# A change to a kernel

A Trainium2 kernel in raw Bass for eight cores. Each change is traced through the code before it is run; then its result is given, and at the end why.

## The inputs

From the reference program:

~~~python
D_MODEL = 1024
BATCH = 1
SEQ = 1024
DEPTH = 1
CHUNK = 64
MIX_WIDTH = D_MODEL
HG_HEADS = 4
HG_DK = 128
HG_DV = 128
HG_WIDTH = HG_HEADS * HG_DV
SW_HEADS = 8
SW_KV_HEADS = 2
SW_GROUP = SW_HEADS // SW_KV_HEADS
SW_HEAD_DIM = 64
SW_WIDTH = SW_HEADS * SW_HEAD_DIM
SW_WINDOW = 128
SW_WIN_CHUNKS = SW_WINDOW // CHUNK
IN_SIZES = (HG_HEADS * HG_DK, HG_HEADS * HG_DK, HG_WIDTH, HG_WIDTH,
            SW_WIDTH, SW_KV_HEADS * SW_HEAD_DIM, SW_KV_HEADS * SW_HEAD_DIM)
IN_OFFS = tuple(int(v) for v in np.cumsum((0,) + IN_SIZES))
IN_COLS = IN_OFFS[-1]
PEER_HEADS = 8
PEER_NKEYS = 128
PEER_NEXP = PEER_NKEYS * PEER_NKEYS
PEER_DKEY = 256
PEER_HALF = PEER_DKEY // 2
PEER_TOPK = 16
PEER_BLOCK = 128
RMS_EPS = 1e-6
kernel_name = "hymba_hgrn2_swa_peer_block"
_drawn_inputs = setup_inputs
def setup_inputs(seed: int = 0) -> dict:
    key = jax.random.key(seed)
    ks = jax.random.split(key, 13)
    f32 = jnp.float32
    nrm = lambda k, shp, sc: jax.random.normal(k, shp, f32) * sc
    return {
        "x": nrm(ks[0], (BATCH, SEQ, D_MODEL), 1.0),
        "norm1_g": 1.0 + nrm(ks[1], (DEPTH, D_MODEL), 0.02),
        "w_in": nrm(ks[2], (DEPTH, D_MODEL, IN_COLS), D_MODEL ** -0.5),
        "hg_lb_logits": nrm(ks[3], (DEPTH + 1, HG_HEADS * HG_DK), 1.0),
        "hg_norm_g": 1.0 + nrm(ks[4], (DEPTH, HG_WIDTH), 0.02),
        "sw_sinks": nrm(ks[5], (DEPTH, SW_HEADS), 0.5),
        "w_out": nrm(ks[6], (DEPTH, MIX_WIDTH, D_MODEL), MIX_WIDTH ** -0.5),
        "norm2_g": 1.0 + nrm(ks[7], (DEPTH, D_MODEL), 0.02),
        "peer_wq": nrm(ks[8], (DEPTH, D_MODEL, PEER_HEADS * PEER_DKEY), D_MODEL ** -0.5),
        "peer_subkeys": nrm(ks[9], (DEPTH, PEER_HEADS, 2, PEER_NKEYS, PEER_HALF), PEER_HALF ** -0.5),
        "peer_u": nrm(ks[10], (DEPTH, PEER_NEXP, D_MODEL), D_MODEL ** -0.5),
        "peer_v": nrm(ks[11], (DEPTH, PEER_NEXP, D_MODEL), PEER_HEADS ** -0.5),
        "final_norm_g": 1.0 + nrm(ks[12], (D_MODEL,), 0.02),
    }
def setup_inputs(seed=0):
    import zlib
    import numpy as np
    out = dict(_drawn_inputs(seed))
    spreads = {}
    factors = {'hg_norm_g': 9.397, 'sw_sinks': 24.164, 'final_norm_g': 24.101, 'norm2_g': 11.208}
    for name, (base, spread) in spreads.items():
        noise = np.random.default_rng([zlib.crc32(name.encode()), seed]).standard_normal(out[name].shape)
        drawn = base * np.exp(spread * noise) if base else spread * noise
        out[name] = __import__('jax').numpy.asarray(drawn.astype(out[name].dtype))
    for name, factor in factors.items():
        out[name] = (out[name] * factor).astype(out[name].dtype)
    return out
~~~

## The kernel

This version passes the check below. Parts that the changes do not touch are left out, as marked.

~~~python
from contextlib import ExitStack
import numpy as np
import concourse.bass as bass
from concourse import mybir
P = 128
F32 = mybir.dt.float32
F32R = mybir.dt.float32r
U32 = mybir.dt.uint32
ALU = mybir.AluOpType
ACT = mybir.ActivationFunctionType
AX_X = mybir.AxisListType.X
NCORES = 8
D = 1024
SEQ = 1024
DC = D // P
PRE = NCORES - 1
HG = 4
HW = HG * P
SW_HEADS, SW_KV, HD, CHUNK = 8, 2, 64, 64
GROUP = SW_HEADS // SW_KV
KV = 2 * SW_KV * HD
WIN = 2 * CHUNK
LEVELS = 7
PH, NKEYS, TOPK = 8, 128, 16
NHK = PH * TOPK
EPS = 1e-6
LOG_FLOOR = 1e-18
ARG_CAP = 80.0
LN_SCALE = 2.0 ** -52
NEG = -3.0e38
PARTS = {"q": (0, HW), "z": (HW, HW), "i": (2 * HW, HW), "gate": (3 * HW, HW),
         "swq": (4 * HW, SW_HEADS * HD), "swkv": (4 * HW + SW_HEADS * HD, KV)}
NORMED = [PRE, 0, 1, PRE - 1] + list(range(2, PRE - 1))
OWN = 0
BATCHES = [slice(0, 1), slice(1, 3), slice(3, 5), slice(5, 1 + PRE)]
def norm_column(j):
    return NORMED.index(j)
def batch_of(column):
    return next(n for n, cols in enumerate(BATCHES) if column < cols.stop)
def shape_constants():
# ... lines 41 to 61 left out
    iota = np.tile(np.arange(TOPK, dtype=np.float32), (P, 1))
# ... lines 63 to 65 left out
    def __init__(self, eng, sem):
        self.eng, self.sem, self.n = eng, sem, 0
    def mark(self, ins):
        self.n += 1
        ins.then_inc(self.sem, 1)
        return self.n
    def until(self, n):
        self.eng.wait_ge(self.sem, n)
    def step(self, ins):
        self.until(self.mark(ins))
def row(ap, width):
    return ap.rearrange("(o n) -> o n", o=1).broadcast_to([P, width])
def inverse_root(nc, s, r, x, tmp):
    s.step(nc.vector.tensor_tensor(tmp, r, r, ALU.mult))
    s.step(nc.vector.tensor_tensor(tmp, tmp, x, ALU.mult))
    s.step(nc.vector.tensor_scalar(tmp, tmp, -0.5, 1.5, ALU.mult, ALU.add))
    s.step(nc.vector.tensor_tensor(r, r, tmp, ALU.mult))
def mixer(nc, a, ident, xown, mixT, wa, wa_lo, wb, wb_lo, quarters, wout, ps, hand):
    with ExitStack() as right, ExitStack() as ctx:
        def sb(name, shape, dt=F32):
            return ctx.enter_context(nc.sbuf_tensor("m_" + name, shape, dt))
        def far(name, shape, dt=F32R):
            return right.enter_context(nc.sbuf_tensor("m_" + name, shape, dt, side="right"))
        def sem(name):
            return ctx.enter_context(nc.semaphore("m_" + name))
        wa_hi = far("wa_hi", [P, 2, DC, HW])
        wb_hi = far("wb_hi", [P, DC, HW])
# ... lines 93 to 101 left out
        stat = sb("stat", [P, 4, 1 + PRE])
# ... lines 103 to 111 left out
        qT, kT = sb("qT", [P, HG, P]), sb("kT", [P, HG, P])
# ... lines 113 to 127 left out
        HALF_OF = {"swq": 0, "q": 1, "swkv": 0, "gate": 1}
        taken = [0]
        def scratch(*shape):
            n = int(np.prod(shape))
            v = wb[:, taken[0]:taken[0] + n]
            taken[0] += n
            assert taken[0] <= DC * HW
            return v.rearrange("p (a b) -> p a b", a=shape[0])
# ... lines 136 to 138 left out
        kvmix = scratch(2, SW_KV * HD)
        def bank(n, k=1, heads=None):
            v = ps[:, n:n + k, :].rearrange("p a b -> p (a b)")
            return v if heads is None else v.rearrange("p (h t) -> p h t", h=heads)
        B_Z, B_I, B_PART, B_BTOT, B_SUF, B_KDV = 0, 1, 2, 3, 4, 5
        B_ZOWN = 3
        B_VOWN, B_CUM, B_KT, B_QT, B_SWQT, B_SWKT = 5, 2, 3, 2, 2, 6
        B_SW = (6, 7)
        B_SQ, B_PT, B_OT, B_LEVELS, B_O, B_ONT, B_OUT = 6, 6, 2, 6, 2, 3, 6
        names = "g1_in xg_in prev_in xown_in tables_in lb_in z0_in z1_in i0_in i1_in swq_in q_in swkv_in gate_in alibi_in level_in xst_in xraw_in"
        L = {n: sem(n) for n in names.split()}
# ... lines 150 to 153 left out
        S = {n: sem(n) for n in names}
# ... lines 155 to 157 left out
        def _(sp):
            def columns_input(j):
                if j > 0:
                    sp.wait_ge(S["xlo"], j)
                sp.dma_start(xraw[:], a["xT"][j]).then_inc(L["xraw_in"], 16)
            def squares_input(k):
                if k > 1:
                    sp.wait_ge(S["ss"], k)
                sp.dma_start(xst[:], a["x"][NORMED[k]]).then_inc(L["xst_in"], 16)
            def half_in(k, part, half):
                cs = slice(half * DC // 2, (half + 1) * DC // 2)
                sp.dma_start(wa[:, k, cs], a["w_" + part][:, cs]).then_inc(L[f"{part}{half}_in"], 16)
            sp.dma_start(xg[:], a["xT"][PRE]).then_inc(L["xg_in"], 16)
            sp.dma_start(g1c[:], a["g1"]).then_inc(L["g1_in"], 16)
            half_in(0, "z", 0)
            columns_input(0)
            for k in range(2):
                sp.dma_start(lb2[:, k, :], row(a["hg_lb_logits"][k], HW)).then_inc(L["lb_in"], 16)
            half_in(0, "z", 1)
            half_in(1, "i", 0)
            sp.dma_start(xown[:], a["x"][PRE]).then_inc(L["xown_in"], 16)
            half_in(1, "i", 1)
            squares_input(1)
            sp.dma_start(ident[:], a["c_ident"]).then_inc(L["tables_in"], 16)
            sp.dma_start(upto[:], a["c_upto"]).then_inc(L["tables_in"], 16)
            sp.dma_start(later[:], a["c_later"]).then_inc(L["tables_in"], 16)
            sp.dma_start(sink[:], row(a["sw_sinks"], SW_HEADS)).then_inc(L["tables_in"], 16)
            sp.dma_start(hgn[:], row(a["hg_norm_g"], HW)).then_inc(L["tables_in"], 16)
            columns_input(1)
            squares_input(2)
            sp.dma_start(stream[0], a["w_swq"]).then_inc(L["swq_in"], 16)
            sp.dma_start(xprev, a["xT_prev"]).then_inc(L["prev_in"], 16)
            columns_input(2)
            sp.dma_start(stream[1], a["w_q"]).then_inc(L["q_in"], 16)
            sp.dma_start(alibi, a["alibi"]).then_inc(L["alibi_in"], 16)
            squares_input(3)
            squares_input(4)
            columns_input(3)
            squares_input(5)
            sp.wait_ge(S["swq_ps"], 1)
            sp.dma_start(stream[0][:, :, 0:KV], a["w_swkv"]).then_inc(L["swkv_in"], 16)
            squares_input(6)
            squares_input(7)
            sp.wait_ge(S["kv_sb"], 1)
            sp.dma_start(level, a["c_level"]).then_inc(L["level_in"], 16)
            columns_input(4)
            sp.wait_ge(S["q_ps"], 1)
            sp.dma_start(stream[1], a["w_gate"]).then_inc(L["gate_in"], 16)
            columns_input(5)
            columns_input(6)
            sp.wait_ge(S["gate_ps"], 1)
            sp.wait_ge(S["oT_ps"], 1)
            sp.dma_start(wout[:], a["w_out"]).then_inc(hand["wout_in"], 16)
            for n in range(4):
                if n == 1:
                    sp.wait_ge(S["pi"], PRE)
                sp.dma_start(quarters[n], a["w_query"][n]).then_inc(hand["wq_in"][n], 16)
        @block.gpsimd
        def _(pool):
            def scale_x(j):
                pool.wait_ge(L["xraw_in"], j * 16 + 16)
                nc.gpsimd.tensor_tensor(xraw[:], xraw[:], g1c[:].unsqueeze(2).broadcast_to([P, DC, P]), ALU.mult).then_inc(S["xs"], 1)
            def rest_of_x(j):
                pool.wait_ge(S["xhi"], j + 1)
                nc.gpsimd.tensor_tensor(xlo[:, j % 2], xraw[:], xhi[:, j % 2].bitcast(F32), ALU.subtract).then_inc(S["xlo"], 1)
            def rest_of_stream(part, rounded):
                for half in range(2):
                    cs = slice(half * DC // 2, (half + 1) * DC // 2)
                    pool.wait_ge(S["wb_hi"], rounded + half + 1)
                    nc.gpsimd.tensor_tensor(stream_lo[1][:, cs], stream[1][:, cs], wb_hi[:, cs].bitcast(F32),
                                            ALU.subtract).then_inc(S[part + "_lo"], 1)
            pool.wait_ge(L["g1_in"], 16)
            for j in range(3):
                scale_x(j)
                rest_of_x(j)
            scale_x(3)
            rest_of_stream("q", 2)
            rest_of_x(3)
            scale_x(4)
            rest_of_x(4)
            rest_of_stream("gate", 4)
            for j in (5, 6):
                scale_x(j)
                rest_of_x(j)
        @block.vector
        def _(dve):
# ... lines 244 to 246 left out
            def inverse_norms(n):
                cols = BATCHES[n]
                dve.wait_ge(S["ss"], cols.stop)
                s.step(v.tensor_scalar(stat[:, 1, cols], stat[:, 0, cols], 1.0 / D, EPS, ALU.mult, ALU.add))
                dve.sem_inc(S["ms"], 1)
                dve.wait_ge(S["rs"], n + 1)
                inverse_root(nc, s, stat[:, 2, cols], stat[:, 1, cols], stat[:, 3, cols])
                dve.sem_inc(S["ready"], 1)
            def rest_of_w(k, half):
                cs = slice(half * DC // 2, (half + 1) * DC // 2)
                dve.wait_ge(S["wa_hi"], 2 * k + half + 1)
                v.tensor_tensor(wa_lo[:, k, cs], wa[:, k, cs], wa_hi[:, k, cs].bitcast(F32), ALU.subtract).then_inc(S["wa_lo"], 1)
            def rest_of_swq():
                for half in range(2):
                    cs = slice(half * DC // 2, (half + 1) * DC // 2)
                    dve.wait_ge(S["wb_hi"], half + 1)
                    v.tensor_tensor(stream_lo[0][:, cs], stream[0][:, cs], wb_hi[:, cs].bitcast(F32), ALU.subtract).then_inc(S["swq_lo"], 1)
            def cap(n):
                dve.wait_ge(S["z_ps"] if n == 0 else S["pz"], max(n, 1))
                col = OWN if n == 0 else norm_column(n - 1)
                v.tensor_scalar(ez[:], bank(B_ZOWN if n == 0 else B_Z), stat[:, 2, col:col + 1], ARG_CAP, ALU.mult, ALU.min).then_inc(S["cap"], 1)
            def keys_and_forget(n):
                dve.wait_ge(S["ex"], n + 1)
                if n == 1:
                    dve.wait_ge(S["kT_ps"], 1)
                    dve.wait_ge(S["b_ps"], 1)
                s.step(v.scalar_tensor_tensor(ff[:], ez[:], 1.0, rz[:], ALU.add, ALU.mult))
                s.step(v.scalar_tensor_tensor(kk[:], ff[:], 2.0, rz[:], ALU.subtract, ALU.mult))
                s.step(v.tensor_tensor(kk[:], kk[:], neg_omlb, ALU.mult))
                s.step(v.tensor_tensor(ff[:], ez[:], kk[:], ALU.mult))
                v.tensor_tensor(ff[:], ff[:], lb, ALU.add).then_inc(S["f"], 1)
            def cap_silu(n):
                dve.wait_ge(S["q_sb" if n == 0 else "gate_sb"], 1)
                e_silu = e_silus[n]
                v.tensor_scalar(e_silu, qg[:, n], -ARG_CAP, -1.0, ALU.max, ALU.mult).then_inc(S["e_silu"], 1)
            def silu(n):
                dve.wait_ge(S["x_silu"], n + 1)
                e_silu = e_silus[n]
                s.step(v.scalar_tensor_tensor(e_silu, e_silu, 1.0, r_silu, ALU.add, ALU.mult))
                s.step(v.scalar_tensor_tensor(e_silu, e_silu, 2.0, r_silu, ALU.subtract, ALU.mult))
                s.step(v.scalar_tensor_tensor(qg[:, n], e_silu, -1.0, qg[:, n], ALU.mult, ALU.mult))
            def decayed_keys(j):
                dve.wait_ge(S["esuf"], j + 1)
                v.tensor_tensor(kd[:], kd[:], kk[:], ALU.mult).then_inc(S["kd"], 1)
            def update_state(j):
                dve.wait_ge(S["kdv_ps"], j + 1)
                for h in range(HG):
                    done = v.scalar_tensor_tensor(state[:, h, :], state[:, h, :], btot[:, h:h + 1],
                                                  bank(B_KDV, 1, HG)[:, h, :], ALU.mult, ALU.add)
                s.step(done)
                dve.sem_inc(S["state"], 1)
            def window_scores():
                dve.wait_ge(L["alibi_in"], 16)
                dve.wait_ge(S["sc_ps"], 1)
                for g in range(SW_KV):
                    hs = slice(g * GROUP, (g + 1) * GROUP)
                    s.step(v.scalar_tensor_tensor(st[:, hs], bank(B_SW[g], 1, GROUP), HD ** -0.5, alibi[:, hs, :], ALU.mult, ALU.add))
                s.step(v.reduce_max(ssum[:, 0, :], st, AX_X))
                s.step(v.tensor_tensor(ssum[:, 0, :], ssum[:, 0, :], sink[:], ALU.max))
                v.tensor_tensor(esink[:], sink[:], ssum[:, 0, :], ALU.subtract)
                v.tensor_tensor(st, st, ssum[:, 0, :].unsqueeze(2).broadcast_to([P, SW_HEADS, WIN]), ALU.subtract).then_inc(S["s"], 1)
            def window_probs():
                dve.wait_ge(S["p"], 1)
                s.step(v.reduce_sum(ssum[:, 0, :], st, AX_X))
                s.step(v.tensor_tensor(ssum[:, 0, :], ssum[:, 0, :], esink[:], ALU.add))
                s.step(v.reciprocal(ssum[:, 1, :], ssum[:, 0, :]))
                v.tensor_tensor(st, st, ssum[:, 1, :].unsqueeze(2).broadcast_to([P, SW_HEADS, WIN]), ALU.mult).then_inc(S["pn"], 1)
# ... lines 314 to 327 left out
            def decayed(h):
                dve.wait_ge(S["E"], h + 1)
                if h == 0:
                    dve.wait_ge(S["qT"], 1)
                    v.tensor_tensor(qb, qT[:], eb[:], ALU.mult)
                s.step(v.tensor_tensor(ke, dec, kT[:, h, :].unsqueeze(1).broadcast_to([P, LEVELS, P]), ALU.mult))
                v.tensor_tensor(dec, dec, qT[:, h, :].unsqueeze(1).broadcast_to([P, LEVELS, P]), ALU.mult).then_inc(S["QK"], 1)
            def weights(h):
                dve.wait_ge(S["hs"], h + 1)
                if h == 0:
                    dve.wait_ge(L["level_in"], 16)
                s.step(v.tensor_tensor(pick, bank(B_LEVELS, 2, LEVELS + 1), level, ALU.mult))
                s.step(v.reduce_sum(attn[:, h, :], pick.rearrange("p l t -> p t l"), AX_X))
                dve.sem_inc(S["at"], 1)
            def outputs():
                dve.wait_ge(S["osq"], HG)
                s.step(v.tensor_scalar(ostat[:, 0, :], ostat[:, 0, :], 1.0 / P, EPS, ALU.mult, ALU.add))
                dve.sem_inc(S["oms"], 1)
                s.step(v.tensor_tensor(oS, bank(B_O, 1, HG), qg[:, 1].rearrange("p (h t) -> p h t", h=HG), ALU.mult))
                dve.wait_ge(S["ors"], 1)
                inverse_root(nc, s, ostat[:, 1, :], ostat[:, 0, :], ostat[:, 2, :])
                v.tensor_tensor(oS, oS, ostat[:, 1, :].unsqueeze(2).broadcast_to([P, HG, P]), ALU.mult).then_inc(S["on"], 1)
# ... lines 350 to 434 left out
        def _(act):
            s = Steps(act, act_steps)
            f = nc.scalar.activation
            def squares(k):
                act.wait_ge(L["xown_in"] if k == 0 else L["xst_in"], max(k, 1) * 16)
                f(bank(B_SQ, 2) if k == 0 else xst[:], xown[:] if k == 0 else xst[:], ACT.Square,
                  accum_out=stat[:, 0, k:k + 1]).then_inc(S["ss"], 1)
            def root(n):
                cols = BATCHES[n]
                act.wait_ge(S["ms"], n + 1)
                s.step(f(stat[:, 2, cols], stat[:, 1, cols], ACT.Ln))
                f(stat[:, 2, cols], stat[:, 2, cols], ACT.Exp, scale=-0.5).then_inc(S["rs"], 1)
            def round_w(k, half):
                cs = slice(half * DC // 2, (half + 1) * DC // 2)
                act.wait_ge(L[f"{'zi'[k]}{half}_in"], 16)
                nc.scalar.copy(wa_hi[:, k, cs], wa[:, k, cs]).then_inc(S["wa_hi"], 1)
            def round_stream(part):
                act.wait_ge(L[part + "_in"], 16)
                if part != "swq":
                    act.wait_ge(S["swq_ps" if part == "q" else "q_ps"], 1)
                for half in range(2):
                    cs = slice(half * DC // 2, (half + 1) * DC // 2)
                    nc.scalar.copy(wb_hi[:, cs], stream[HALF_OF[part]][:, cs]).then_inc(S["wb_hi"], 1)
            def round_x(j):
                act.wait_ge(S["xs"], j + 1)
                if j >= 2:
                    act.wait_ge(S["pi"], j - 1)
                nc.scalar.copy(xhi[:, j % 2], xraw[:]).then_inc(S["xhi"], 1)
            def exps(n):
                act.wait_ge(S["cap"], n + 1)
                s.step(f(ez[:], ez[:], ACT.Exp))
                s.step(f(rz[:], ez[:], ACT.Ln, bias=unit[:], scale=LN_SCALE))
                f(rz[:], rz[:], ACT.Exp, bias=undo[:], scale=-1.0).then_inc(S["ex"], 1)
            def exps_silu(n):
                act.wait_ge(S["e_silu"], n + 1)
                e_silu = e_silus[n]
                s.step(f(e_silu, e_silu, ACT.Exp))
                s.step(f(r_silu, e_silu, ACT.Ln, bias=unit[:], scale=LN_SCALE))
                f(r_silu, r_silu, ACT.Exp, bias=undo[:], scale=-1.0).then_inc(S["x_silu"], 1)
            def log_forget(n):
                act.wait_ge(S["f"], n + 1)
                f(ff[:], ff[:], ACT.Ln, bias=tiny[:]).then_inc(S["logf"], 1)
            def scaled(to, src, made, done):
                act.wait_ge(S["ready"], 1)
                act.wait_ge(S[made], 1)
                f(to, src, ACT.Copy, scale=stat[:, 2, OWN:OWN + 1]).then_inc(S[done], 1)
            def own_kv():
                act.wait_ge(S["prev_ps"], 1)
                own = bank(B_PART)[:, 0:KV]
                before = ps[CHUNK:, B_PART, KV:2 * KV]
                f(swkv[:].rearrange("p n d -> p (n d)"), own, ACT.Copy, scale=stat[:, 2, OWN:OWN + 1])
                f(kvmix[:CHUNK].rearrange("p n d -> p (n d)"), own[:CHUNK], ACT.Copy, scale=stat[:CHUNK, 2, OWN:OWN + 1])
                col = norm_column(PRE - 1)
                act.wait_ge(S["ready"], batch_of(col) + 1)
                f(kvmix[CHUNK:].rearrange("p n d -> p (n d)"), before, ACT.Copy, scale=stat[CHUNK:, 2, col:col + 1]).then_inc(S["kv_sb"], 1)
            def decay_suffix(j):
                act.wait_ge(S["suf_ps"], j + 1)
                if j > 0:
                    act.wait_ge(S["kdv_ps"], j)
                    act.wait_ge(S["state"], j)
                f(kd[:], bank(B_SUF), ACT.Exp)
                f(btot[:], bank(B_BTOT)[:, 0:HG], ACT.Exp).then_inc(S["esuf"], 1)
            def values(j):
                act.wait_ge(S["pi"], j + 1)
                if j > 0:
                    act.wait_ge(S["kdv_ps"], j)
                col = norm_column(j)
                act.wait_ge(S["ready"], batch_of(col) + 1)
                f(vp[:], bank(B_I), ACT.Copy, scale=stat[:, 2, col:col + 1]).then_inc(S["vp"], 1)
            def decays(h):
                act.wait_ge(S["Dl"], h + 1)
                f(dec, dec, ACT.Exp).then_inc(S["E"], 1)
# ... lines 507 to 597 left out
            for h in range(HG):
                f(kd[:, h * P:(h + 1) * P], bank(B_O, 1, HG)[:, h, :], ACT.Square, accum_out=ostat[:, 0, h:h + 1]).then_inc(S["osq"], 1)
            act.wait_ge(S["oms"], 1)
            s.step(f(ostat[:, 1, :], ostat[:, 0, :], ACT.Ln))
            f(ostat[:, 1, :], ostat[:, 1, :], ACT.Exp, scale=-0.5).then_inc(S["ors"], 1)
            act.wait_ge(S["onT_ps"], 1)
            nc.scalar.copy(mixT[:, 0:HG, :], bank(B_ONT, 1, HG)).then_inc(hand["mixed"], 1)
        @block.tensor
        def _(pe):
            mm, tr = nc.tensor.matmul, nc.tensor.transpose
            def three_products(out, x2, w2, halves=None):
                (xh, xl), (wh, wl) = x2, w2
                for c in range(DC):
                    if halves and c % (DC // 2) == 0:
                        pe.wait_ge(halves[0], halves[1] + c // (DC // 2) + 1)
                    for m, (xv, wv) in enumerate(((xh, wh), (xh, wl), (xl, wh))):
                        done = mm(out, xv[:, c, :], wv[:, c, :], start=(c == 0 and m == 0), stop=(c == DC - 1 and m == 2))
                return done
            def project(k, out, done_sem):
                three_products(out, (xo_hi, xo_lo), (wa_hi[:, k], wa_lo[:, k]), (S["wa_lo"], 2 * k)).then_inc(S[done_sem], 1)
            def project_stream(part):
                three_products(bank(B_PART), (xo_hi, xo_lo), (wb_hi, stream_lo[HALF_OF[part]]),
                               (S[part + "_lo"], 0)).then_inc(S[part + "_ps"], 1)
            def forgets_before(j):
                pe.wait_ge(S["xlo"], j + 1)
                if j > 0:
                    pe.wait_ge(S["cap"], j + 1)
                three_products(bank(B_Z), (xhi[:, j % 2], xlo[:, j % 2]), (wa_hi[:, 0], wa_lo[:, 0])).then_inc(S["pz"], 1)
            def values_before(j):
                if j > 0:
                    pe.wait_ge(S["vp"], j)
                three_products(bank(B_I), (xhi[:, j % 2], xlo[:, j % 2]), (wa_hi[:, 1], wa_lo[:, 1])).then_inc(S["pi"], 1)
            def suffix_sums(j):
                pe.wait_ge(S["logf"], j + 2)
                if j == 0:
                    pe.wait_ge(S["kT"], 1)
                else:
                    pe.wait_ge(S["esuf"], j)
                mm(bank(B_SUF), later[:], ff[:], start=True, stop=True)
                for h in range(HG):
                    done = mm(bank(B_BTOT)[:, h:h + 1], ff[:, h * P:(h + 1) * P], ones[:], start=True, stop=True)
                done.then_inc(S["suf_ps"], 1)
# ... lines 640 to 649 left out
            def turned(to, src, done_sem):
                for h in range(HG):
                    done = tr(bank(to, 1, HG)[:, h, :], src[:, h * P:(h + 1) * P], ident[:])
                done.then_inc(S[done_sem], 1)
            def level_scores(h):
                pe.wait_ge(S["QK"], h + 1)
                if h == 0:
                    pe.wait_ge(S["s"], 1)
                else:
                    pe.wait_ge(S["pT"], 1)
                    pe.wait_ge(S["at"], h)
                sc = bank(B_LEVELS, 2, LEVELS + 1)
                for n in range(LEVELS):
                    mm(sc[:, n, :], ke[:, n, :], dec[:, n, :], start=True, stop=True)
                mm(sc[:, LEVELS, :], kT[:, h, :], qT[:, h, :], start=True, stop=True).then_inc(S["hs"], 1)
            def window_keys():
                pe.wait_ge(L["swkv_in"], 16)
                pe.wait_ge(S["swq_sb"], 1)
                for c in range(DC):
                    mm(bank(B_PART)[:, 0:KV], xg[:, c, :], stream[0][:, c, 0:KV], start=(c == 0), stop=(c == DC - 1))
                pe.wait_ge(S["xpg"], 1)
                for c in range(DC):
                    done = mm(ps[CHUNK:, B_PART, KV:2 * KV], xprev[:, c, :], stream[0][:, c, 0:KV], start=(c == 0), stop=(c == DC - 1))
                done.then_inc(S["prev_ps"], 1)
            def window_turned():
                pe.wait_ge(S["kv_sb"], 1)
                pe.wait_ge(S["ss"], 1)
                for i in range(GROUP):
                    tr(bank(B_SWQT, 1, GROUP)[:, i, :], swq[:, i].rearrange("p g d -> p (g d)"), ident[:])
                tr(bank(B_SWKT)[:, P:2 * P], swkv[:, 0], ident[:])
                tr(bank(B_SWKT)[:, 2 * P:3 * P], kvmix[:, 0], ident[:]).then_inc(S["swT_ps"], 1)
# ... lines 681 to 690 left out
            def window_probs_turned():
                pe.wait_ge(S["pn"], 1)
                pe.wait_ge(S["at"], 1)
                for h in range(SW_HEADS):
                    done = tr(bank(B_PT, 2, SW_HEADS)[:, h, :], st[:, h], ident[:])
                done.then_inc(S["pT_ps"], 1)
# ... lines 697 to 706 left out
            def window_half_out(first, end):
                for half, c in [(half, c) for half in range(2) for c in range(HG, DC)][first:end]:
                    mm(bank(B_OUT + half), mixT[:, c, :], wout[:, c, half * HW:(half + 1) * HW], start=(c == HG), stop=False)
# ... lines 710 to 748 left out
            suffix_sums(4)
            pe.wait_ge(S["qT"], 1)
            project_stream("gate")
            level_scores(2)
# ... lines 753 to 760 left out
            suffix_sums(6)
            pe.wait_ge(S["at"], HG)
            pe.wait_ge(S["oT"], 1)
            for h in range(HG):
# ... lines 765 to 772 left out
            done.then_inc(S["O_ps"], 1)
            window_half_out(3, 7)
            pe.wait_ge(S["on"], 1)
            turned(B_ONT, oS.rearrange("p h t -> p (h t)"), "onT_ps")
            window_half_out(7, D // HW * (DC - HG))
def experts(nc, a, ident, xown, mixT, quarters, rings, LATE, wout, ps, hand):
    with ExitStack() as ctx:
        def sb(name, shape, dt=F32):
            return ctx.enter_context(nc.sbuf_tensor("e_" + name, shape, dt))
        def sem(name):
            return ctx.enter_context(nc.semaphore("e_" + name))
        RING, DIAGS, SET = 12, 8, 4
        ON_PE = NHK - 2
        u, vr = [r[:, 0:D] for r in rings], [r[:, D:2 * D] for r in rings]
        skT = sb("skT", [P, 2 * PH, NKEYS])
        grow = sb("grow", [P, D])
        iota = sb("iota", [P, TOPK])
        h2 = sb("h2", [P, D])
        hT = sb("hT", [P, DC, P])
        qT = sb("qT", [P, 2, 2, P])
        ss = sb("ss", [P, PH, 2, NKEYS])
        junk = sb("junk", [P, 2, D])
        diag = sb("diag", [P, DIAGS, P])
        v12, i12f, c12f = (sb(n, [P, 2, TOPK]) for n in ("v12", "i12f", "c12f"))
        i12, c12 = (sb(n, [P, 2, TOPK], U32) for n in ("i12", "c12"))
        cand = sb("cand", [P, TOPK, TOPK])
# ... lines 799 to 802 left out
        rowf, rows = sb("rowf", [P, TOPK]), sb("rows", [P, PH, TOPK], U32)
        gates = sb("gates", [P, PH, TOPK])
        zsum = sb("zsum", [P, 2])
        dots, acts, wts = (sb(n, [P, NHK]) for n in ("dots", "acts", "wts"))
        g2c = sb("g2c", [P, DC])
        sumsq, stat = sb("sumsq", [P, 2, 2]), sb("stat", [P, 5, 2])
        def bank(n, k=1, parts=None):
            v = ps[:, n:n + k, :].rearrange("p a b -> p (a b)")
            return v if parts is None else v.rearrange("p (h t) -> p h t", h=parts)
        B_H, B_Q, B_S, B_Y = 0, 2, 4, 6
        sk_in, g2c_in, g2_in, gf_in, iota_in, out_sem = (sem(n) for n in ("sk_in", "g2c_in", "g2_in", "gf_in", "iota_in", "out_sem"))
        HALVES = [slice(half * HW, (half + 1) * HW) for half in range(2)]
        uv_in = [sem(f"uv_in{n}") for n in range(RING)]
        names = "out_ps x1 ss ms rs h2 xT_ps hT q_ps qT s_ps ss_sb sx gx rows gates dot diag wts vd y fin".split()
        S = {n: sem(n) for n in names}
        act_steps, dve_steps = sem("act_steps"), sem("dve_steps")
        block = ctx.enter_context(nc.Block())
        @block.sync
        def _(sp):
            sp.dma_start(g2c[:], a["g2"]).then_inc(g2c_in, 16)
            sp.dma_start(grow[:], row(a["norm2_g"], D)).then_inc(g2_in, 16)
            sp.dma_start(skT[:], a["subkeysT"]).then_inc(sk_in, 16)
            sp.dma_start(iota[:], a["c_iota"]).then_inc(iota_in, 16)
            sp.wait_ge(S["h2"], 1)
            sp.dma_start(grow[:], row(a["final_norm_g"], D)).then_inc(gf_in, 16)
            for half in range(2):
                sp.wait_ge(S["fin"], half + 1)
                sp.dma_start(a["out"][:, HALVES[half]], h2[:, HALVES[half]]).then_inc(out_sem, 16)
            sp.wait_ge(out_sem, 32)
        @block.gpsimd
        def _(pool):
            def gather(s):
                if s >= RING:
                    pool.wait_ge(S["vd"], s - RING + 1)
                elif s == LATE:
                    pool.wait_ge(S["q_ps"], 2)
                at = rows[:, s // TOPK, s % TOPK:s % TOPK + 1]
                pool.indirect_dma_start(rings[s % RING], None, a["peer_uv"],
                                        bass.IndirectOffsetOnAxis(ap=at, axis=0)).then_inc(uv_in[s % RING], 16)
            for s in range(NHK):
                if s == 0:
                    pool.wait_ge(S["rows"], 1)
                elif s == TOPK // 2:
                    pool.wait_ge(S["rows"], 2)
                elif s % TOPK == 0:
                    pool.wait_ge(S["rows"], s // TOPK + 2)
                gather(s)
        @block.vector
        def _(dve):
            s = Steps(dve, dve_steps)
            v = nc.vector
            def add_to_x(done_sem, half):
                dve.wait_ge(done_sem, half + 1)
                v.tensor_tensor(xown[:, HALVES[half]], xown[:, HALVES[half]], bank(B_Y + half), ALU.add).then_inc(S["x1"], 1)
            def inverse_norm(n):
                total, mean, root, tmp = (stat[:, k, n:n + 1] for k in range(1, 5))
                dve.wait_ge(S["ss"], 2 * n + 2)
                s.step(v.tensor_tensor(total, sumsq[:, n, 0:1], sumsq[:, n, 1:2], ALU.add))
                s.step(v.tensor_scalar(mean, total, 1.0 / D, EPS, ALU.mult, ALU.add))
                dve.sem_inc(S["ms"], 1)
                dve.wait_ge(S["rs"], n + 1)
                inverse_root(nc, s, root, mean, tmp)
                return root
            def first8(pair):
                return [s.mark(v.max(vals[:, 0:8], src)) for src, vals, _ in pair][-1]
            def drop8(pair, width):
                for n, (src, vals, idx) in enumerate(pair):
                    v.max_index(idx[:, 0:8], vals[:, 0:8], src)
                    done = s.mark(v.match_replace(rest[:, n, 0:width], vals[:, 0:8], src, NEG))
                s.until(done)
            def next8(pair, width):
                s.until([s.mark(v.max(vals[:, 8:16], rest[:, n, 0:width])) for n, (_, vals, _) in enumerate(pair)][-1])
            def find8(pair, width):
                s.until([s.mark(v.max_index(idx[:, 8:16], vals[:, 8:16], rest[:, n, 0:width]))
                         for n, (_, vals, idx) in enumerate(pair)][-1])
            def against_best(h):
                s.step(v.tensor_tensor(gates[:, h, :], best[:], best[:, 0:1].broadcast_to([P, TOPK]), ALU.subtract))
                dve.sem_inc(S["sx"], 1)
            def locate(h, lo, hi, n):
# ... lines 882 to 895 left out
                else:
                    s.step(v.scalar_tensor_tensor(rowf[:, ks], e12[:, 0, ks], float(NKEYS), e12[:, 1, ks], ALU.mult, ALU.add))
                    v.tensor_copy(rows[:, h, ks], rowf[:, ks]).then_inc(S["rows"], 1)
            def choose_first():
                for n in range(6):
                    choose(0, n)
                sums = cand[:].rearrange("p m n -> p (m n)")
                s.step(v.max_index(besti[:, 0:8], best[:, 0:8], sums))
                for n in range(6):
                    locate(0, 0, 8, n)
                s.step(v.match_replace(rest[:, 0, :], best[:, 0:8], sums, NEG))
                for n in (7, 8):
                    choose(0, n)
                for n in range(6):
                    locate(0, 8, TOPK, n)
                against_best(0)
                choose(0, 15)
            def choose(h, n):
                keys = [(ss[:, h, c, :], v12[:, c, :], i12[:, c, :]) for c in range(2)]
                sums = [(cand[:].rearrange("p m n -> p (m n)"), best[:], besti[:])]
                if n == 0:
                    dve.wait_ge(S["ss_sb"], h + 1)
                    s.until(first8(keys))
                elif n == 1:
                    drop8(keys, NKEYS)
                elif n == 2:
                    next8(keys, NKEYS)
                elif n == 3:
                    find8(keys, NKEYS)
                elif n == 4:
                    v.tensor_copy(i12f[:], i12[:])
                    s.step(v.tensor_tensor(cand[:], v12[:, 0, :].unsqueeze(2).broadcast_to([P, TOPK, TOPK]),
                                           v12[:, 1, :].unsqueeze(1).broadcast_to([P, TOPK, TOPK]), ALU.add))
                elif n == 5:
                    s.until(first8(sums))
                elif n == 6:
                    drop8(sums, TOPK * TOPK)
                elif n == 7:
                    next8(sums, TOPK * TOPK)
                elif n == 8:
                    find8(sums, TOPK * TOPK)
                elif n == 9:
                    against_best(h)
                    locate(h, 0, TOPK, 0)
                elif n < 15:
                    locate(h, 0, TOPK, n - 9)
                else:
                    dve.wait_ge(S["gx"], h + 1)
                    s.step(v.reduce_sum(zsum[:, 0:1], gates[:, h, :], AX_X))
                    s.step(v.reciprocal(zsum[:, 1:2], zsum[:, 0:1]))
                    v.tensor_scalar(gates[:, h, :], gates[:, h, :], zsum[:, 1:2], None, ALU.mult).then_inc(S["gates"], 1)
            for half in range(2):
                add_to_x(S["out_ps"], half)
            dve.wait_ge(g2c_in, 16)
            for half in range(2):
                cs = slice(half * DC // 2, (half + 1) * DC // 2)
                dve.wait_ge(S["xT_ps"], half + 1)
                v.tensor_tensor(hT[:, cs, :], bank(B_H + half, 1, DC // 2), g2c[:, cs].unsqueeze(2).broadcast_to([P, DC // 2, P]),
                                ALU.mult).then_inc(S["hT"], 1)
            root = inverse_norm(0)
            dve.wait_ge(g2_in, 16)
            v.scalar_tensor_tensor(h2[:], xown[:], root, grow[:], ALU.mult, ALU.mult).then_inc(S["h2"], 1)
            dve.wait_ge(iota_in, 16)
            choose_first()
            for slot in range(NHK):
                h, k = divmod(slot, TOPK)
                dve.wait_ge(uv_in[slot % RING], 16 * (slot // RING) + 16)
                if slot >= 2:
                    dve.wait_ge(S["dot"], slot - 1)
                v.scalar_tensor_tensor(junk[:, slot % 2], u[slot % RING], 1.0, h2[:], ALU.mult, ALU.mult,
                                       accum_out=dots[:, slot:slot + 1]).then_inc(S["dot"], 1)
                if h + 1 < PH and k <= 5:
                    for n in range(3 * k, min(3 * k + 3, 16)):
                        choose(h + 1, n)
            dve.wait_ge(S["wts"], 1)
            for slot in range(ON_PE, NHK):
                s.step(v.scalar_tensor_tensor(xown[:], vr[slot % RING], wts[:, slot:slot + 1], xown[:], ALU.mult, ALU.add))
            for half in range(2):
                add_to_x(S["y"], half)
            root = inverse_norm(1)
            dve.wait_ge(gf_in, 16)
            for cs in HALVES:
                v.scalar_tensor_tensor(h2[:, cs], xown[:, cs], root, grow[:, cs], ALU.mult, ALU.mult).then_inc(S["fin"], 1)
        @block.scalar
        def _(act):
            s = Steps(act, act_steps)
            f = nc.scalar.activation
            def squares(n):
                if n > 0:
                    act.wait_ge(S["dot"], NHK)
                for half, cs in enumerate(HALVES):
                    act.wait_ge(S["x1"], 2 * n + half + 1)
                    f(junk[:, 0, cs], xown[:, cs], ACT.Square, accum_out=sumsq[:, n, half:half + 1]).then_inc(S["ss"], 1)
                act.wait_ge(S["ms"], n + 1)
                s.step(f(stat[:, 3, n:n + 1], stat[:, 2, n:n + 1], ACT.Ln))
                f(stat[:, 3, n:n + 1], stat[:, 3, n:n + 1], ACT.Exp, scale=-0.5).then_inc(S["rs"], 1)
            def queries(h):
                act.wait_ge(S["q_ps"], h + 1)
                if h >= 2:
                    act.wait_ge(S["s_ps"], h - 1)
                nc.scalar.copy(qT[:, h % 2], bank(B_Q + h % 2)[:, 0:2 * P].rearrange("p (n t) -> p n t", n=2)).then_inc(S["qT"], 1)
            def scores(h):
                act.wait_ge(S["h2"], 1)
                act.wait_ge(S["s_ps"], h + 1)
                f(ss[:, h], bank(B_S + h % 2)[:, 0:2 * P].rearrange("p (n t) -> p n t", n=2), ACT.Copy,
                  scale=stat[:, 3, 0:1]).then_inc(S["ss_sb"], 1)
            def exps(h):
                act.wait_ge(S["sx"], h + 1)
                f(gates[:, h, :], gates[:, h, :], ACT.Exp).then_inc(S["gx"], 1)
            squares(0)
            for h in range(2):
                queries(h)
                scores(h)
            exps(0)
            for n in range(NHK // SET):
                h, part = divmod(n, TOPK // SET)
                if part == 0 and h + 2 < PH:
                    queries(h + 2)
                if part == 1 and h + 2 < PH:
                    scores(h + 2)
                if part == 1 and h + 1 < PH:
                    exps(h + 1)
                at = slice(n * SET, (n + 1) * SET)
                act.wait_ge(S["dot"], (n + 1) * SET)
                s.step(f(acts[:, at], dots[:, at], ACT.Gelu))
                if part == 0:
                    act.wait_ge(S["gates"], h + 1)
                for slot in range(n * SET, (n + 1) * SET):
                    k = slot % TOPK
                    done = s.mark(f(wts[:, slot:slot + 1], gates[:, h, k:k + 1], ACT.Copy, scale=acts[:, slot:slot + 1]))
                s.until(done)
                if (n + 1) * SET > ON_PE:
                    act.sem_inc(S["wts"], 1)
                for slot in range(n * SET, min((n + 1) * SET, ON_PE)):
                    if slot >= DIAGS:
                        act.wait_ge(S["vd"], slot - DIAGS + 1)
                    f(diag[:, slot % DIAGS], ident[:], ACT.Copy, scale=wts[:, slot:slot + 1]).then_inc(S["diag"], 1)
            nc.scalar.preload_act_table_set("natural_log_exp_and_others")
            squares(1)
        @block.tensor
        def _(pe):
            mm, tr = nc.tensor.matmul, nc.tensor.transpose
            def queries(h):
                if h % 2 == 0:
                    pe.wait_ge(hand["wq_in"][h // 2], 16)
                if h >= 2:
                    pe.wait_ge(S["qT"], h - 1)
                w = quarters[h // 2]
                for n in range(2):
                    at = (h % 2 * 2 + n) * P
                    for c in range(DC):
                        if h == 0 and n == 0 and c % (DC // 2) == 0:
                            pe.wait_ge(S["hT"], c // (DC // 2) + 1)
                        done = mm(bank(B_Q + h % 2)[:, n * P:(n + 1) * P], w[:, c, at:at + P], hT[:, c, :], start=(c == 0), stop=(c == DC - 1))
                done.then_inc(S["q_ps"], 1)
            def scores(h):
                pe.wait_ge(S["qT"], h + 1)
                if h >= 2:
                    pe.wait_ge(S["ss_sb"], h - 1)
                for n in range(2):
                    done = mm(bank(B_S + h % 2)[:, n * P:(n + 1) * P], qT[:, h % 2, n, :], skT[:, 2 * h + n, :], start=True, stop=True)
                done.then_inc(S["s_ps"], 1)
            pe.wait_ge(hand["mixed"], 1)
            for half in range(2):
                for c in range(HG):
                    done = mm(bank(B_Y + half), mixT[:, c, :], wout[:, c, HALVES[half]], start=False, stop=(c == HG - 1))
                done.then_inc(S["out_ps"], 1)
            for c in range(DC):
                if c % (DC // 2) == 0:
                    pe.wait_ge(S["x1"], c // (DC // 2) + 1)
                done = tr(bank(B_H, 2, DC)[:, c, :], xown[:, c * P:(c + 1) * P], ident[:])
                if (c + 1) % (DC // 2) == 0:
                    done.then_inc(S["xT_ps"], 1)
            queries(0)
            pe.wait_ge(sk_in, 16)
            scores(0)
            queries(1)
            scores(1)
            for n in range(NHK // SET):
                h, part = divmod(n, TOPK // SET)
                if part == 0 and h + 2 < PH:
                    queries(h + 2)
                if part == 1 and h + 2 < PH:
                    scores(h + 2)
                for slot in range(n * SET, min((n + 1) * SET, ON_PE)):
                    pe.wait_ge(S["diag"], slot + 1)
                    for half in range(2):
                        done = mm(bank(B_Y + half), diag[:, slot % DIAGS], vr[slot % RING][:, HALVES[half]],
                                  start=(slot == 0), stop=(slot == ON_PE - 1))
                        if slot == ON_PE - 1:
                            done.then_inc(S["y"], 1)
                    if slot < ON_PE - 1:
                        done.then_inc(S["vd"], 1)
def build(nc, a):
    with ExitStack() as ctx:
        def sb(name, shape, dt=F32):
            return ctx.enter_context(nc.sbuf_tensor(name, shape, dt))
        def sem(name):
            return ctx.enter_context(nc.semaphore(name))
        ident = sb("ident", [P, P])
        xown = sb("xown", [P, D])
        mixT = sb("mixT", [P, DC, P])
        with nc.sbuf_tensor("wa", [P, 2, DC, HW], F32) as wa, nc.sbuf_tensor("wb", [P, 2 * DC * HW], F32) as wb:
            pass
        wa_lo, wb_lo = sb("wa_lo", [P, 2, DC, HW], F32R), sb("wb_lo", [P, 2 * DC * HW], F32R)
        ps = ctx.enter_context(nc.psum_tensor("ps", [P, 8, 512], F32))
        hand = {"mixed": sem("mixed"), "wout_in": sem("wout_in"), "wq_in": [sem(f"wq_in{n}") for n in range(4)]}
        def far(name, shape):
            return nc.sbuf_tensor(name, shape, F32, side="right")
# ... lines 1105 to 1116 left out
    def arr(n):
        return np.ascontiguousarray(inputs[n])
    def parts_first(w):
        return np.ascontiguousarray(w.reshape(DC, P, -1).transpose(1, 0, 2))
    shared, first, alibi = shape_constants()
    w_in, wq = arr("w_in")[0], arr("peer_wq")[0]
    for n, (at, width) in PARTS.items():
# ... lines 1124 to 1135 left out
    before = np.concatenate([np.zeros((PRE, P, D), x.dtype), x], 0)
# ... lines 1137 to 1143 left out
def kernel(**inputs):
# ... lines 1145 to 1148 left out
    a = {name: nc.dram_tensor(name, v.shape, mybir.dt.from_np(v.dtype), kind="ExternalInput").ap()
         for name, v in maps[0].items()}
    a["out"] = nc.dram_tensor("out", (P, D), F32, kind="ExternalOutput").ap()
# ... lines 1152 to 1155 left out
~~~

## The check

Each version is built for the chip and then run in the instruction-level simulator with its race detector on. The run must end, and the outputs must be finite and agree with the reference within bounds. A version can fail by a data race, a semaphore race, a deadlock, NaN or inf, wrong values, a read of memory that it has not written, or a refusal by the build. The simulator fills memory that was never written with NaN and refuses most reads of bytes that still belong to an earlier tile.

## Change 1, to the kernel above

~~~diff
--- before.py
+++ after.py
@@ -76,8 +76,11 @@
 def row(ap, width):
     return ap.rearrange("(o n) -> o n", o=1).broadcast_to([P, width])
 def inverse_root(nc, s, r, x, tmp):
-    s.step(nc.vector.tensor_tensor(tmp, r, r, ALU.mult))
-    s.step(nc.vector.tensor_tensor(tmp, tmp, x, ALU.mult))
+    if r.shape[1] == 1:
+        s.step(nc.vector.scalar_tensor_tensor(tmp, r, r, x, ALU.mult, ALU.mult))
+    else:
+        s.step(nc.vector.tensor_tensor(tmp, r, r, ALU.mult))
+        s.step(nc.vector.tensor_tensor(tmp, tmp, x, ALU.mult))
     s.step(nc.vector.tensor_scalar(tmp, tmp, -0.5, 1.5, ALU.mult, ALU.add))
     s.step(nc.vector.tensor_tensor(r, r, tmp, ALU.mult))
 def mixer(nc, a, ident, xown, mixT, wa, wa_lo, wb, wb_lo, quarters, wout, ps, hand):
@@ -782,7 +785,10 @@
         def sem(name):
             return ctx.enter_context(nc.semaphore("e_" + name))
         RING, DIAGS, SET = 12, 8, 4
+        TAPER = (2, 2, 1, 1, 1, 1)
         ON_PE = NHK - 2
+        sizes = [SET] * ((NHK - sum(TAPER)) // SET) + list(TAPER)
+        GROUPS = [slice(sum(sizes[:n]), sum(sizes[:n + 1])) for n in range(len(sizes))]
         u, vr = [r[:, 0:D] for r in rings], [r[:, D:2 * D] for r in rings]
         skT = sb("skT", [P, 2 * PH, NKEYS])
         grow = sb("grow", [P, D])
@@ -813,7 +819,7 @@
         sk_in, g2c_in, g2_in, gf_in, iota_in, out_sem = (sem(n) for n in ("sk_in", "g2c_in", "g2_in", "gf_in", "iota_in", "out_sem"))
         HALVES = [slice(half * HW, (half + 1) * HW) for half in range(2)]
         uv_in = [sem(f"uv_in{n}") for n in range(RING)]
-        names = "out_ps x1 ss ms rs h2 xT_ps hT q_ps qT s_ps ss_sb sx gx rows gates dot diag wts vd y fin".split()
+        names = "out_ps x1 ss ms rs h2 xT_ps hT q_ps qT s_ps ss_sb sx gx rows gates dot diag wts vd y xf xgf root fin0 fin1".split()
         S = {n: sem(n) for n in names}
         act_steps, dve_steps = sem("act_steps"), sem("dve_steps")
         block = ctx.enter_context(nc.Block())
@@ -826,7 +832,7 @@
             sp.wait_ge(S["h2"], 1)
             sp.dma_start(grow[:], row(a["final_norm_g"], D)).then_inc(gf_in, 16)
             for half in range(2):
-                sp.wait_ge(S["fin"], half + 1)
+                sp.wait_ge(S[f"fin{half}"], 1)
                 sp.dma_start(a["out"][:, HALVES[half]], h2[:, HALVES[half]]).then_inc(out_sem, 16)
             sp.wait_ge(out_sem, 32)
         @block.gpsimd
@@ -847,6 +853,10 @@
                 elif s % TOPK == 0:
                     pool.wait_ge(S["rows"], s // TOPK + 2)
                 gather(s)
+            pool.wait_ge(gf_in, 16)
+            for half, cs in enumerate(HALVES):
+                pool.wait_ge(S["xf"], half + 1)
+                nc.gpsimd.tensor_tensor(h2[:, cs], xown[:, cs], grow[:, cs], ALU.mult).then_inc(S["xgf"], 1)
         @block.vector
         def _(dve):
             s = Steps(dve, dve_steps)
@@ -856,7 +866,7 @@
                 v.tensor_tensor(xown[:, HALVES[half]], xown[:, HALVES[half]], bank(B_Y + half), ALU.add).then_inc(S["x1"], 1)
             def inverse_norm(n):
                 total, mean, root, tmp = (stat[:, k, n:n + 1] for k in range(1, 5))
-                dve.wait_ge(S["ss"], 2 * n + 2)
+                dve.wait_ge(S["ss"], 2 + n)
                 s.step(v.tensor_tensor(total, sumsq[:, n, 0:1], sumsq[:, n, 1:2], ALU.add))
                 s.step(v.tensor_scalar(mean, total, 1.0 / D, EPS, ALU.mult, ALU.add))
                 dve.sem_inc(S["ms"], 1)
@@ -959,6 +969,9 @@
             choose_first()
             for slot in range(NHK):
                 h, k = divmod(slot, TOPK)
+                if slot == NHK - 1:
+                    for half in range(2):
+                        add_to_x(S["y"], half)
                 dve.wait_ge(uv_in[slot % RING], 16 * (slot // RING) + 16)
                 if slot >= 2:
                     dve.wait_ge(S["dot"], slot - 1)
@@ -968,27 +981,39 @@
                     for n in range(3 * k, min(3 * k + 3, 16)):
                         choose(h + 1, n)
             dve.wait_ge(S["wts"], 1)
-            for slot in range(ON_PE, NHK):
-                s.step(v.scalar_tensor_tensor(xown[:], vr[slot % RING], wts[:, slot:slot + 1], xown[:], ALU.mult, ALU.add))
-            for half in range(2):
-                add_to_x(S["y"], half)
+            dve.wait_ge(S["x1"], 4)
+            s.step(v.scalar_tensor_tensor(xown[:], vr[ON_PE % RING], wts[:, ON_PE:ON_PE + 1], xown[:], ALU.mult, ALU.add))
+            dve.wait_ge(S["wts"], 2)
+            for cs in HALVES:
+                v.scalar_tensor_tensor(xown[:, cs], vr[(NHK - 1) % RING][:, cs], wts[:, NHK - 1:NHK], xown[:, cs],
+                                       ALU.mult, ALU.add).then_inc(S["xf"], 1)
+            dve.wait_ge(S["xf"], 2)
+            s.step(v.scalar_tensor_tensor(junk[:, 0, HALVES[1]], xown[:, HALVES[1]], 1.0, xown[:, HALVES[1]], ALU.mult, ALU.mult,
+                                          accum_out=sumsq[:, 1, 1:2]))
             root = inverse_norm(1)
-            dve.wait_ge(gf_in, 16)
-            for cs in HALVES:
-                v.scalar_tensor_tensor(h2[:, cs], xown[:, cs], root, grow[:, cs], ALU.mult, ALU.mult).then_inc(S["fin"], 1)
+            dve.sem_inc(S["root"], 1)
+            dve.wait_ge(S["xgf"], 2)
+            v.tensor_scalar(h2[:, HALVES[1]], h2[:, HALVES[1]], root, None, ALU.mult).then_inc(S["fin1"], 1)
         @block.scalar
         def _(act):
             s = Steps(act, act_steps)
             f = nc.scalar.activation
-            def squares(n):
-                if n > 0:
-                    act.wait_ge(S["dot"], NHK)
-                for half, cs in enumerate(HALVES):
-                    act.wait_ge(S["x1"], 2 * n + half + 1)
-                    f(junk[:, 0, cs], xown[:, cs], ACT.Square, accum_out=sumsq[:, n, half:half + 1]).then_inc(S["ss"], 1)
+            def rough_root(n):
                 act.wait_ge(S["ms"], n + 1)
                 s.step(f(stat[:, 3, n:n + 1], stat[:, 2, n:n + 1], ACT.Ln))
                 f(stat[:, 3, n:n + 1], stat[:, 3, n:n + 1], ACT.Exp, scale=-0.5).then_inc(S["rs"], 1)
+            def first_squares():
+                for half, cs in enumerate(HALVES):
+                    act.wait_ge(S["x1"], half + 1)
+                    f(junk[:, 0, cs], xown[:, cs], ACT.Square, accum_out=sumsq[:, 0, half:half + 1]).then_inc(S["ss"], 1)
+                rough_root(0)
+            def last_squares():
+                act.wait_ge(S["xf"], 1)
+                f(junk[:, 1, HALVES[0]], xown[:, HALVES[0]], ACT.Square, accum_out=sumsq[:, 1, 0:1]).then_inc(S["ss"], 1)
+                rough_root(1)
+                act.wait_ge(S["root"], 1)
+                act.wait_ge(S["xgf"], 1)
+                f(h2[:, HALVES[0]], h2[:, HALVES[0]], ACT.Copy, scale=stat[:, 3, 1:2]).then_inc(S["fin0"], 1)
             def queries(h):
                 act.wait_ge(S["q_ps"], h + 1)
                 if h >= 2:
@@ -1002,36 +1027,35 @@
             def exps(h):
                 act.wait_ge(S["sx"], h + 1)
                 f(gates[:, h, :], gates[:, h, :], ACT.Exp).then_inc(S["gx"], 1)
-            squares(0)
+            first_squares()
             for h in range(2):
                 queries(h)
                 scores(h)
             exps(0)
-            for n in range(NHK // SET):
-                h, part = divmod(n, TOPK // SET)
-                if part == 0 and h + 2 < PH:
+            for at in GROUPS:
+                h, k = divmod(at.start, TOPK)
+                if k == 0 and h + 2 < PH:
                     queries(h + 2)
-                if part == 1 and h + 2 < PH:
+                if k == SET and h + 2 < PH:
                     scores(h + 2)
-                if part == 1 and h + 1 < PH:
+                if k == SET and h + 1 < PH:
                     exps(h + 1)
-                at = slice(n * SET, (n + 1) * SET)
-                act.wait_ge(S["dot"], (n + 1) * SET)
+                act.wait_ge(S["dot"], at.stop)
                 s.step(f(acts[:, at], dots[:, at], ACT.Gelu))
-                if part == 0:
+                if k == 0:
                     act.wait_ge(S["gates"], h + 1)
-                for slot in range(n * SET, (n + 1) * SET):
+                for slot in range(at.start, at.stop):
                     k = slot % TOPK
                     done = s.mark(f(wts[:, slot:slot + 1], gates[:, h, k:k + 1], ACT.Copy, scale=acts[:, slot:slot + 1]))
                 s.until(done)
-                if (n + 1) * SET > ON_PE:
+                if at.stop > ON_PE:
                     act.sem_inc(S["wts"], 1)
-                for slot in range(n * SET, min((n + 1) * SET, ON_PE)):
+                for slot in range(at.start, min(at.stop, ON_PE)):
                     if slot >= DIAGS:
                         act.wait_ge(S["vd"], slot - DIAGS + 1)
                     f(diag[:, slot % DIAGS], ident[:], ACT.Copy, scale=wts[:, slot:slot + 1]).then_inc(S["diag"], 1)
             nc.scalar.preload_act_table_set("natural_log_exp_and_others")
-            squares(1)
+            last_squares()
         @block.tensor
         def _(pe):
             mm, tr = nc.tensor.matmul, nc.tensor.transpose
~~~

### Trace

**Step 1. Hunks in order.**
- `inverse_root`: one `scalar_tensor_tensor` replaces two multiplies when `r.shape[1] == 1`.
- `TAPER`, `sizes`, `GROUPS`: new grouping for the scalar engine.
- `names`: `fin` goes; `xf xgf root fin0 fin1` come.
- Sync: output DMAs wait on `fin0` and `fin1`.
- GpSimd: after the gathers, `h2 = xown * grow` by halves, on `xf` and `gf_in`.
- `inverse_norm`: waits `ss >= 2 + n`.
- Vector loop: `add_to_x(S["y"], …)` moves ahead of slot 127's dot.
- Vector tail: slot 126 whole, slot 127 by halves, own square sum of half 1, root, final scale of half 1.
- Scalar: `squares` splits into `first_squares`, `last_squares`, `rough_root`; the loop runs over `GROUPS`; half 0 is scaled here.

**Step 2. `inverse_root`.** The operand order elsewhere is (out, in0, scalar, in1, op0, op1), so the new line gives `(r*r)*x`, the same as the two multiplies. The printed callers with width 1 are `stat[:, k, n:n + 1]` in `experts` and `stat[:, 2, cols]` in the mixer for `BATCHES[0] = slice(0, 1)`; the integer index drops its dimension, so `shape[1]` is 1. The other batches have widths 2, 2 and 3, and `ostat[:, 1, :]` has 4: old path. Is the pointer scalar stale? The Trainium skill's VectorE page warns that a [P,1] statistic from the previous op is read stale without a semaphore. Here `r` comes from the scalar engine and is covered by `dve.wait_ge(S["rs"], n + 1)`; `x` was stepped. All operands are fp32 SBUF over 128 partitions, starting in one quadrant.

**Step 3. Groups.** `sum(TAPER)` is 8, so there are 120/4 = 30 groups of 4, then [120,122), [122,124), [124,125), [125,126), [126,127), [127,128). They cover 128 slots. First trip: start 0, k=0, `queries(2)`. Second: start 4, k=4=`SET`, `scores(2)`, `exps(1)`. Group [112,116): k=0, waits `gates >= 8`. Taper starts have k = 8, 10, 12, 13, 14, 15, so neither branch fires wrongly. The inner `k = slot % TOPK` overwrites `k` only after its last test. The tensor engine's schedule by `SET` still meets the same calls at slots 0 and 4 of each head.

**Step 4. Does the earlier wait on `y` deadlock?** The vector engine stands before slot 127 waiting for `y >= 1`, having issued dots 0 to 126. `y` comes from slot 125's matmuls, which need `diag >= 126`. That diag belongs to group [125,126), which waits `dot >= 126`: dots 0 to 125, already issued. It also waits `vd >= 125 - 8 + 1 = 118`, met by matmul slot 117. Dot 126 needs gather 126, which waits `vd >= 115`; gather 127 waits `vd >= 116`. With the old group of four, [124,128) would have needed `dot >= 128` and closed a cycle; the taper removes that. The chain advances.

**Step 5. PSUM at the move.** Slot 125 issues bank 6 with stop and `y`, then bank 7 with stop and `y`. `add_to_x` half 0 waits `y >= 1` and reads bank 6 while bank 7 may still be written. These are different banks, and matmuls complete in program order by the TensorE page of the Trainium skill. Half 1 waits `y >= 2`. No later matmul touches either bank.

**Step 6. `xown` at the move.** Earlier readers are the first squares (waited through `ss >= 2`), the transposes (`xT_ps`), and the `h2` product, whose completion `S["h2"]` feeds `scores` on the scalar engine, hence `diag` and `y`. The x1 count reaches 3 and 4 here; the tensor engine's waits on 1 and 2 were met before. Only one engine increments it. Nothing earlier is left open.

**Step 7. Tail accumulation.** `wts` is increased only for stops above 126: stops 127 and 128, two increments, each after `s.until(done)`. `wts >= 1` covers `wts[:, 126]`; `x1 >= 4` covers both additions. Slot 126 reads ring 126 % 12 = 6 and slot 127 ring 7, both landed by the loop's `uv_in` waits, with no later gather overwriting them. The slot 126 update is stepped. `wts >= 2` precedes the two half updates, which touch disjoint columns. The half 1 square then follows `xf >= 2`. The sum is unchanged apart from rounding order.

**Step 8. Can GpSimd overwrite `h2` while a dot reads it?** The pool waits only for `gf_in` and `xf >= 1`, and dot 127 reads all of `h2`. The `xf` producer was issued after `dve.wait_ge(S["wts"], 2)`. That second increment follows the group [127,128) and its `act.wait_ge(S["dot"], at.stop)` with stop 128. Dot 127 has therefore completed before any `xf` producer starts. The `wts` chain closes it.

**Step 9. Other operands of the product.** `grow` is reloaded after `h2 >= 1`, so the `norm2_g` reader is finished, and the pool waits `gf_in >= 16`. All three operands are SBUF fp32, legal for GpSimd. The second product waits `xf >= 2`. Neither pool instruction reads what the other wrote, so the warning about cores not ordered between pool instructions does not apply. `xown` is only read from here on.

**Step 10. `junk` and `sumsq`.** The scalar engine writes `junk[:, 1]` half 0; its last writer was dot 127, covered by `dot >= 128`. The vector engine writes `junk[:, 0]` half 1; dot 126 last wrote it, finished through the `wts` waits. `sumsq[:, 1, 0:1]` is written by the scalar engine with `ss` going to 3, and `inverse_norm(1)` waits exactly 3. `sumsq[:, 1, 1:2]` is written by the stepped vector operation, whose accumulator form matches the dots. For n=0, `ss >= 2` needs both first squares. Both halves are present each time.

**Step 11. The root hand-over.** `ms` goes to 2, `rough_root(1)` waits 2 and raises `rs` to 2, then the vector engine refines `stat[:, 3, 1:2]` with steps, the last being waited on before `dve.sem_inc(S["root"], 1)`. The scalar engine issues its final scale only after `root` and `xgf >= 1`. Is there a cycle? `rough_root(1)` needs only the `ss` it has already issued and the vector's sums; `xgf` needs `xf` and `gf_in`, not `root`. There is none.

**Step 12. Final scales and output.** The scalar engine scales half 0 in place with `ACT.Copy` and a [P,1] scale, a form used for `diag`. `Square`, `Ln`, `Exp` and `Copy` follow the natural-log preload; the ScalarE page says cheap functions such as copy are in every set. The pool may still be writing half 1, which is disjoint. The vector engine waits `xgf >= 2` before half 1. Each output DMA waits for the semaphore of its own half. Since two engines finish the halves, separate `fin0` and `fin1` leave no wait that either could meet. No printed use of `fin` remains.

**Step 13. Resources.** No buffer is added; four semaphores net are added, about 46 here plus six in `hand`. `build`, `locate` and the mixer's left-out lines are not judged.

**Step 14. Weighing.** No suspicion stayed open. The riskiest new access is the pool's write to `h2` against dot 127's read, closed by `dve.wait_ge(S["wts"], 2)` with `act.wait_ge(S["dot"], at.stop)`. Next is the early `y` wait, closed by the one-slot groups. The forecast is that the version should run to its end with values within bounds.

Verdict before the run: it passes the check (chance of passing: 91 in 100).

### Result

The version passed the check. It also gave the right result on a Trainium2 chip.

## Why change 1 passed

A near version failed with a data race:

~~~text
RaceCondition: Single-core race (core 0)
READ(xown) without proper synchronization with prior op WRITE(xown) which is DVE instruction #599, but this READ is only synchronized with DVE instructions through #598.
Prior Instruction I-2949 : DVE TensorTensor wait:S[e_y]>=1 out=[dt.float32@xown_set:[[1024, 128], [1, 512]]] in=[dt.float32@xown_set:[[1024, 128], [1, 512]], dt.float32@ps_set+3072:[[4096, 128], [1, 512]]] op=AluOpType.add  update:S[e_x1]++1
[cut]
~~~

From that version to this one:

~~~diff
--- before.py
+++ after.py
@@ -982,4 +982,5 @@
                         choose(h + 1, n)
             dve.wait_ge(S["wts"], 1)
+            dve.wait_ge(S["x1"], 4)
             s.step(v.scalar_tensor_tensor(xown[:], vr[ON_PE % RING], wts[:, ON_PE:ON_PE + 1], xown[:], ALU.mult, ALU.add))
             dve.wait_ge(S["wts"], 2)
~~~

The change moves `add_to_x(S["y"], half)` ahead of slot 127's dot, so those two writes of `xown` now come just before the vector engine's slot 126 update reads `xown[:]`. `dve.wait_ge(S["wts"], 1)` does not order them. Its increment follows group [126,127), which waits for `dot` at 127. That proves dots 0 to 126 finished, and all of them were issued before the additions. `dve.wait_ge(S["wts"], 2)` would imply dot 127, but it stands after the update. Only `dve.wait_ge(S["x1"], 4)` covers both additions: two increments from the first pair, two from this one.

The near version lacks exactly that line. Its message names the prior write as the addition with `wait:S[e_y]>=1` on `ps_set+3072`, which is 6 * 512: bank 6, half 0. It is instruction #599, while the reader is synchronized only through #598, likely dot 126. The reader's own line is cut from the message; by the code it is the slot 126 update, the only read of `xown` that follows `dve.wait_ge(S["wts"], 1)` and precedes `dve.wait_ge(S["wts"], 2)`.

The deciding rule is in the message: issue order on this engine does not make a read after a write safe without a wait or an explicit drain. In the kernel before the change, the updates came first, each under `s.step`, and the additions of `y` followed, so neither of those two additions preceded an update.

The trace in hindsight. The forecast was right. Step 7 decided it: "`wts >= 1` covers `wts[:, 126]`; `x1 >= 4` covers both additions" keeps the two waits' duties apart, and the near run confirms that the second is needed. The recount agrees: 30 groups of 4 plus six taper groups, `vd` 118, 115 and 116, rings 6 and 7, 46 semaphores plus six. Step 14 names the `h2` overwrite as the riskiest access; that risk is real and closed, but the near failure was in `xown`. The pass settles for the simulator, and the chip run agrees with, the early `y` wait of step 4, the pool's product of steps 8 and 9, and the hand-over of step 11. Step 13 leaves `build`, `locate` and parts of the mixer unjudged.

To carry over. When a write on the vector engine is moved in front of that engine's own later read of the same buffer, find an explicit drain between them, or a wait whose increment comes from that write or from a compute instruction issued after it on that engine. A count returned by another engine proves, of the vector engine's own compute, only what that engine's waits had covered.
